# A change to a kernel

A Trainium2 kernel in raw Bass. Each change is traced through the code before it is run; then its result is given, and at the end why.

## The inputs

From the reference program:

~~~python
D_MODEL = 1024
BATCH = 1
SEQ = 256
DEPTH = 1
DEC_BATCH = 1
DEC_SEQ = 2048
PAST_LEN = 256
GRID_W = 64
CONV_DIM = 512
CONV_WIDTH = 31
N_HEADS = 8
QK_NOPE = 64
QK_ROPE = 32
V_DIM = 64
Q_LORA = 256
KV_LORA = 128
N_EXPERTS = 16
EXPERT_FF = 512
EC_FACTOR = 2
ROPE_BASE = 10000.0
Q_BLOCK = 128
EPS = 1e-6
IN_SIZES = (2 * CONV_DIM, Q_LORA, KV_LORA, QK_ROPE, 2 * D_MODEL)
IN_COLS = sum(IN_SIZES)
IN_SPLITS = tuple(int(s) for s in np.cumsum(IN_SIZES)[:-1])
kernel_name = 'hybrid_conformer_mla_ec_moe_diffusion_step'
~~~

The reference program's inputs, by name, type and shape:

~~~text
x_prompt: float32 [1, 256, 1024]
x_sample: float32 [1, 2048, 1024]
cache_ckv: float32 [1, 1, 256, 128]
cache_kpe: float32 [1, 1, 256, 32]
c: float32 [1, 1024]
c_ctx: float32 [1024]
w_ada: float32 [1, 1024, 6144]
b_ada: float32 [1, 6144]
norm1: float32 [1, 1024]
w_in: float32 [1, 1024, 3488]
conv_dw: float32 [1, 31, 512]
conv_dw_b: float32 [1, 512]
conv_ln_g: float32 [1, 512]
conv_ln_b: float32 [1, 512]
w_conv_out: float32 [1, 512, 1024]
q_norm: float32 [1, 256]
w_qb: float32 [1, 256, 768]
kv_norm: float32 [1, 128]
w_kvb: float32 [1, 128, 1024]
w_o_mla: float32 [1, 512, 1024]
w_out: float32 [1, 1024, 1024]
norm2: float32 [1, 1024]
w_router: float32 [1, 1024, 16]
w_e_gate: float32 [1, 16, 1024, 512]
w_e_up: float32 [1, 16, 1024, 512]
w_e_down: float32 [1, 16, 512, 1024]
final_norm: float32 [1024]
~~~

## The kernel

This version passes the check below. Parts that the changes do not touch are left out, as marked.

~~~python
from contextlib import ExitStack
import numpy as np
import concourse.bass as bass
from concourse import mybir
F32 = mybir.dt.float32
F32R = mybir.dt.float32r
U32 = mybir.dt.uint32
ACT = mybir.ActivationFunctionType
ALU = mybir.AluOpType
AX = mybir.AxisListType
P = 128
D = 1024
KD = D // P
S = 2048
PR = 256
T = S + PR
PAST = 256
KEYS = PAST + T
# ... lines 19 to 22 left out
CT = CONV // P
TAPS = 31
PAD = TAPS // 2
H = 8
NOPE, ROPE, DV = 64, 32, 64
HQ = NOPE + ROPE
# ... lines 29 to 38 left out
SM_SCALE = float(HQ) ** -0.5
# ... lines 40 to 47 left out
class Scope:
# ... lines 49 to 55 left out
    def sem(self, name):
        sem = self.ctx.enter_context(self.nc.semaphore(f"{self.tag}_{name}"))
        self.numbers.append(sem.num)
        return sem
    def sems(self, name, n):
        return [self.sem(f"{name}{k}") for k in range(n)]
# ... lines 62 to 73 left out
def front_phase(nc, t, hT_hi, hT_lo, ident, silu, kept):
    AU = 16
    NBL = len(BLOCKS)
    PAIRS = T // P // 2
    VS = S + 2 * PAD
    VW = VS + PR + 2 * PAD
    CW = VS + PR
    KINDS = ["m"] * 4 + (["a", "b"] + ["g"] * 4) * CT
    J = len(KINDS)
    FRONT_OUT = [(j, b) for b in range(NBL) for j in range(2)]
# ... lines 84 to 89 stand in the diff
        raw = p.sb("raw", [P, KD, P])
        w_hi, w_lo = p.sb("w_hi", [P, 2, KD, P], F32R), p.sb("w_lo", [P, 2, KD, P], F32R)
        r1 = p.sb("r1", [P, VW + CW])
        r2 = p.sb("r2", [P, (PO + 2) * BLK])
        wm = p.sb("wm", [P, 2, 2, BLK])
        mrow = p.sb("mrow", [P, BLK])
        dw = p.sb("dw", [P, CT, TAPS + 1])
# ... lines 97 to 113 left out
        wa_ld, raw_ld = p.sems("wa_ld", 3), p.sem("raw_ld")
# ... lines 115 to 118 left out
        stage_st, conv_st = p.sems("stage_st", PO), p.sem("conv_st")
# ... lines 120 to 132 left out
        with nc.Block() as block:
# ... lines 134 to 194 left out
            def _(act):
# ... lines 196 to 228 left out
                def store(n):
# ... lines 230 to 232 left out
                    if KINDS[j] == "g":
                        g = GATES.index(j)
# ... lines 235 to 260 left out
                for j in range(2, J):
                    if KINDS[j] == "a":
                        split_hi(j + 1)
                        c = pair_index(j)
                        for b, (tok, size) in enumerate(BLOCKS):
# ... lines 266 to 271 left out
                    elif KINDS[j] in "mg":
# ... lines 273 to 282 left out
            def _(pe):
# ... lines 284 to 316 left out
                def row_unit(n):
                    g, k, half = n // 16, n % 16 // 2, n % 2
                    pe.wait_ge(wm_ld[n % 2], 16 * (n // 2) + 16)
                    if g and k == 0:
                        pe.wait_ge(row_done, 4)
                    for i in range(2):
                        q = 2 * half + i
                        mm = pe.matmul(acc[32 * q:32 * q + 2, :], silu[:, k], wm[:, n % 2, i], start=(k == 0), stop=(k == KD - 1))
                    mm.then_inc(row_mm, 1)
# ... lines 326 to 340 left out
                for n, (j, b) in enumerate(FRONT_OUT):
# ... lines 342 to 345 left out
                for j in range(2, J):
# ... lines 347 to 360 left out
                            mm = passes(pb[:, q % 2], j + 1, b)
                            mm.then_inc(b_done, 1)
                            if b == NBL - 1:
                                pe.wait_ge(b_done, q + 1)
                                pe.sem_inc(tile_done, 1)
                    elif KINDS[j] in "mg":
                        pe.wait_ge(lo_done, j + 1)
# ... lines 368 to 375 stand in the diff
                    dve.wait_ge(hi_done, j + 1)
                    dve.tensor_tensor(w_lo[:, j % 2], raw[:], w_hi[:, j % 2].bitcast(F32), ALU.subtract).then_inc(lo_done, 1)
                def normalise(q):
                    dve.wait_ge(sq_done, 2 * q + 2)
                    dve.tensor_scalar(meansq[:, q % 2], sumsq[:, q % 2], 1.0 / D, EPS, ALU.mult, ALU.add).then_inc(ms_done, 1)
                    dve.wait_ge(root_done, q + 1)
                    dve.reciprocal(rstd[:, q % 2], root[:, q % 2]).then_inc(rstd_done, 1)
# ... lines 383 to 386 left out
                def evacuate(q):
# ... lines 388 to 394 left out
                    for m in range(4):
                        dve.wait_ge(xhi_done, 4 * q + m + 1)
                        dve.tensor_tensor(hT_lo[:, 2 * m:2 * m + 2, tok:tok + 256], tp[:, m].rearrange("p (k n) -> p k n", k=2),
                                          hT_hi[:, 2 * m:2 * m + 2, tok:tok + 256].bitcast(F32), ALU.subtract
# ... lines 399 to 435 left out
                def add_rows(g):
                    dve.wait_ge(row_mm, 16 * g + 16)
                    dve.wait_ge(brow_ld, 64 * g + 64)
                    for q in range(4):
                        part = slice(32 * q, 32 * q + 2)
                        dve.tensor_tensor(mrow[part, :], acc[part, :], mrow[part, :], ALU.add).then_inc(row_done, 1)
# ... lines 442 to 459 left out
                for j in range(2, J):
# ... lines 461 to 464 left out
                        for b in range(NBL):
                            if b == NBL - 1:
                                split_lo(j + 2)
                            product(c, b)
                    elif KINDS[j] in "mg":
                        if j + 1 < J:
# ... lines 471 to 480 stand in the diff
    TILES = [n // P for _, n in BLOCKS]
    OUT = []
    for b in range(NBL):
        OUT += [(b, "v", i) for i in range(4)] + [(b, "k", i) for i in range(4)]
        for i in range(2):
            OUT += [(b, "n", 2 * i), (b, "n", 2 * i + 1), (b, "r", i)] + ([(b, "p", i)] if b < NB else [])
    AT = {o: n for n, o in enumerate(OUT)}
# ... lines 488 to 494 left out
    with ExitStack() as ctx:
# ... lines 496 to 503 left out
        wq, wk, wv = p.sb("wq", [P, 2, 8 * P]), p.sb("wk", [P, H * NOPE]), p.sb("wv", [P, H * DV])
# ... lines 505 to 515 left out
        lat_ld, gain_ld, cached_ld, kr_ld = p.sems("lat_ld", RING), p.sem("gain_ld"), p.sem("cached_ld"), p.sem("kr_ld")
        wq_ld, wk_ld, wv_ld, trig_ld = p.sem("wq_ld"), p.sem("wk_ld"), p.sem("wv_ld"), p.sem("trig_ld")
        side_st, kpe_st = p.sem("side_st"), p.sem("kpe_st")
        sa_st, sd_st = p.sems("sa_st", SA), p.sems("sd_st", SD)
# ... lines 520 to 526 left out
        with nc.Block() as block:
            @block.sync
            def _(sp):
                def load(b):
                    tok, n = BLOCKS[b]
                    if b >= RING:
                        sp.wait_ge(qlo_done, b - RING + 1)
                        sp.wait_ge(clo_done, b - RING + 1)
                    sp.dma_start(lat[:, b % RING, :, 0:n], t["misc"][0:3 * P, tok:tok + n].rearrange("(k p) n -> p k n", p=P)
                                 ).then_inc(lat_ld[b % RING], 16)
                def store(o):
                    b, kind, i = o
                    tok, n = BLOCKS[b]
                    if kind == "r":
                        s = ROTATED.index(o)
                        sp.wait_ge(rope_done, s + 1)
                        sp.dma_start(t["qr"][i * P:(i + 1) * P, tok:tok + n], sd[:, s % SD, 0:n]).then_inc(sd_st[s % SD], 16)
                        return
                    s = STAGED.index(o)
                    sp.wait_ge(taken, TAKES.index(o) + 1)
                    if kind == "k":
                        dst, n = t["k"][i * P:(i + 1) * P, b * BLK:(b + 1) * BLK], BLK
                    else:
                        dst = t["qn"][i * P:(i + 1) * P, tok:tok + n]
                    sp.dma_start(dst, sa[:, s % SA, 0:n]).then_inc(sa_st[s % SA], 16)
                load(0)
# ... lines 553 to 557 left out
                load(1)
                sp.dma_start(cos[:], t["cos"]).then_inc(trig_ld, 16)
                sp.dma_start(sin[:], t["sin"]).then_inc(trig_ld, 16)
                for b in range(NB):
                    rows = slice(b * ROPE, (b + 1) * ROPE)
                    sp.dma_start(kx[rows, :], t["misc"][3 * P:3 * P + ROPE, b * BLK:(b + 1) * BLK]).then_inc(kr_ld, 16)
                    sp.dma_start(kp[rows, :], t["misc"][3 * P + ROPE:3 * P + 2 * ROPE, b * BLK:(b + 1) * BLK]).then_inc(kr_ld, 16)
                    sp.dma_start(kcos[rows, :], t["cos"][0:ROPE, b * BLK:(b + 1) * BLK]).then_inc(kr_ld, 16)
                    sp.dma_start(ksin[rows, :], t["sin"][0:ROPE, b * BLK:(b + 1) * BLK]).then_inc(kr_ld, 16)
                sp.dma_start(t["kpe"][:, 0:PAST], t["cache_kpe"]).then_inc(side_st, 16)
                sp.dma_start(t["kpe"][:, PAST + S:], t["misc"][3 * P:3 * P + ROPE, S:]).then_inc(side_st, 16)
                sp.dma_start(t["new_kpe"], t["misc"][3 * P:3 * P + ROPE, S:]).then_inc(side_st, 16)
                for b in range(NBL):
                    if b + RING < NBL:
                        load(b + RING)
                    if b == 2:
                        sp.wait_ge(kpe_part, 3)
                        for r in range(NB):
                            sp.dma_start(t["kpe"][:, PAST + r * BLK:PAST + (r + 1) * BLK], kx[r * ROPE:(r + 1) * ROPE, :]
# ... lines 577 to 589 left out
            def _(act):
# ... lines 591 to 607 left out
                def take(o):
# ... lines 609 to 611 left out
                    if kind == "v":
                        act.activation(V[:, :, 4 * b + i, :], po[:, n % PO].rearrange("p (h d) -> p h d", h=H), ACT.Copy
                                       ).then_inc(taken, 1)
                    else:
                        s, size = STAGED.index(o), BLK if kind == "k" else BLOCKS[b][1]
# ... lines 617 to 645 left out
            def _(pe):
                def sums(b):
                    pe.wait_ge(sq_done, b + 1)
                    wait(pe, root_done, 2 * b)
                    for i in range(TILES[b]):
                        cols = slice(i * P, (i + 1) * P)
# ... lines 652 to 658 left out
                def spread(b):
                    n = BLOCKS[b][1]
                    wait(pe, norm_done, 3 * b)
                    for x, kind in enumerate((1, 0)):
                        pe.wait_ge(diag_done, 8 * b + TILES[b] * (x + 1))
                        pe.matmul(bc[:, kind, 0:n], ones, diag[:, kind, 0:n], start=True, stop=True).then_inc(bc_done, 1)
                def project(o):
# ... lines 666 to 668 left out
                    if n >= PO:
                        before = OUT[n - PO]
                        if before[1] in "rp":
                            pe.wait_ge(turned_done, ROPES.index(before) + 1)
                        else:
                            pe.wait_ge(taken, TAKES.index(before) + 1)
                    if kind == "v":
                        keys = slice((4 * b + i) * P, (4 * b + i + 1) * P)
# ... lines 677 to 679 left out
                    elif kind == "k":
                        keys, m = slice(b * BLK, (b + 1) * BLK), slice(i * P, (i + 1) * P)
# ... lines 682 to 684 left out
                    else:
                        at = {"n": 4 * (i // 2) + i % 2, "r": 4 * i + 2, "p": 4 * i + 3}[kind]
                        m = slice(at * P, (at + 1) * P)
# ... lines 688 to 717 left out
            def _(pool):
# ... lines 719 to 721 left out
                pool.tensor_tensor(ckv_lo[:, 0:PAST], cached[:], ckv_hi[:, 0:PAST].bitcast(F32), ALU.subtract).then_inc(cached_lo, 1)
                pool.wait_ge(wv_split, 1)
                pool.tensor_tensor(wv_lo[:], wv[:], wv_hi[:].bitcast(F32), ALU.subtract).then_inc(wv_done, 1)
                pool.wait_ge(wk_split, 1)
                pool.tensor_tensor(wk_lo[:], wk[:], wk_hi[:].bitcast(F32), ALU.subtract).then_inc(wk_done, 1)
                def low(b):
                    tok, n = BLOCKS[b]
                    cols = slice(PAST + tok, PAST + tok + n)
                    pool.wait_ge(chi_done, b + 1)
                    pool.tensor_tensor(ckv_lo[:, cols], lat[:, b % RING, 2, 0:n], ckv_hi[:, cols].bitcast(F32), ALU.subtract
# ... lines 732 to 742 left out
            def _(dve):
# ... lines 744 to 759 left out
                def low(b):
                    tok, n = BLOCKS[b]
                    dve.wait_ge(qhi_done, b + 1)
                    dve.tensor_tensor(qn_lo[:, :, tok:tok + n], lat[:, b % RING, 0:2, 0:n],
                                      qn_hi[:, :, tok:tok + n].bitcast(F32), ALU.subtract).then_inc(qlo_done, 1)
                def rotate(b, i):
                    o = (b, "r", i)
                    tok, n = BLOCKS[b]
                    s, first, at = ROTATED.index(o), ROPES.index(o), AT[o]
# ... lines 769 to 775 left out
                    cols = slice(tok, tok + n)
# ... lines 777 to 787 left out
                for k in range(2):
                    dve.wait_ge(wq_split, k + 1)
                    dve.tensor_tensor(wq_lo[:, k], wq[:, k], wq_hi[:, k].bitcast(F32), ALU.subtract).then_inc(wq_done, 1)
# ... lines 791 to 798 left out
def attention_phase(nc, t, V, ident, raw, c_ld, room, other, wc_hi, wc_lo, wo_hi, wo_lo):
    NS = 9
    STEPS = [(h, b, c) for h in range(H) for b in range(NB + 1) for c in range(NS if b < NB else 1)]
    G = len(STEPS)
    PER = G // H
# ... lines 804 to 806 left out
    PIECES = 8
    KC, QC = KEYS // 4, T // 4
    AT = {4 + 5 * r // 2: r for r in range(PIECES)}
    FIRST = (0, 4, 1, 2, 3, 5, 6, 7)
# ... lines 811 to 826 left out
    with ExitStack() as ctx:
        p = Scope(nc, ctx, "at")
        q_hi = [room[0:HQ + 1, 0:T], other[0:HQ + 1, 0:T]]
        q_lo = [room[0:HQ, T:2 * T], p.sb("q_lo1", [HQ, T], F32R)]
        k_hi = [room[0:HQ + 1, 2 * T:2 * T + KEYS], other[0:HQ + 1, T:T + KEYS]]
        k_lo = [room[0:HQ, 2 * T + KEYS:2 * T + 2 * KEYS], p.sb("k_lo1", [HQ, KEYS], F32R)]
# ... lines 833 to 835 left out
        raw_k, raw_q = raw[0:HQ, 0:KEYS], raw[0:HQ, KEYS:KEYS + T]
        w = p.sb("w", [P, NW, 2, BLK])
        part = p.sb("part", [P, 2, 2, BLK])
        ones = p.sb("ones", [P, DV])
        o = p.sb("o", [P, 2, BLK])
        mpart, mfin = p.sb("mpart", [P, 4, NS]), p.sb("mfin", [P, 4])
        sc = p.ps("sc", [P, 4, BLK])
# ... lines 843 to 854 stand in the diff
        LOADS = [(h, l - 4) for h, l in SPLITS]
        def weight(i):
            hi, lo = (wc_hi, wc_lo) if i < CT else (wo_hi, wo_lo)
            return hi[:, i % CT], lo[:, i % CT]
        def piece(u, r, rows):
            if r < 4:
                c = slice(r * KC, (r + 1) * KC)
# ... lines 862 to 867 stand in the diff
            bank = sc[:, 2 + half] if m < LA and m % 2 else mx[:, half]
            return bank.rearrange("p (q n) -> p q n", n=256)
        FULL = [0]
        for g in range(G):
            FULL.append(FULL[-1] + (STEPS[g][1] < NB))
# ... lines 873 to 884 stand in the diff
                    h, b = j // BH, j % BH
                    tok, n = BLOCKS[b]
                    sp.wait_ge(o_done, j + 1)
                    for half in range(2):
                        at, rows = tok + half * n // 2, half * DV
                        sp.dma_start(t["o"][h * DV:(h + 1) * DV, at:at + n // 2], o[rows:rows + DV, j % 2, 0:n // 2]
                                     ).then_inc(o_st[j % 2], 16)
                        if h < H - 1:
                            sp.dma_start(t["sums"][h:h + 1, at:at + n // 2], o[rows:rows + 1, j % 2, 256:256 + n // 2]
                                         ).then_inc(o_st[j % 2], 16)
                def stored(s, j):
                    blocks = [i for i in range(j + 1) if i % 2 == s]
                    return sum(64 if i < BH * (H - 1) else 32 for i in blocks)
                def load_sums(h):
                    for s in range(2):
                        sp.wait_ge(o_st[s], stored(s, BH * h + BH - 1))
                    sp.dma_start(sums[:], t["sums"][h].rearrange("(p n) -> p n", p=P)).then_inc(sums_ld, 16)
                def store_inverse(h):
# ... lines 903 to 918 stand in the diff
                        load_conv()
                    for b in range(BH):
                        store(BH * h + b)
                        if h and b == 1:
                            store_inverse(h - 1)
                    if h < H - 1:
                        load_sums(h)
                for s in range(2):
                    sp.wait_ge(o_st[s], stored(s, BH * H - 1))
                sp.wait_ge(inv_st, 16 * (H - 1))
# ... lines 929 to 938 stand in the diff
                    if j >= BH * (H - 1):
                        return
                    act.wait_ge(sum_mm, j + 1)
                    wait(act, o_st[j % 2], 64 * (j // 2))
                    act.activation(o[:, j % 2], acc[:, j % 2], ACT.Copy).then_inc(o_done, 1)
                act.wait_ge(kpe_ld, 16)
                for r in FIRST:
                    split(0, r, slice(0, HQ))
                act.activation(k_hi[1][NOPE:HQ, :], raw_k[NOPE:HQ, :], ACT.Copy).then_inc(kpe_hi, 1)
                for g, (h, b, c) in enumerate(STEPS):
# ... lines 949 to 961 left out
                    if l in AT and h + 1 < H:
                        split(h + 1, AT[l])
                    if (h, l) in LOADS:
                        i = LOADS.index((h, l))
                        wait(act, w_lo_done, i)
                        act.dma_start(wraw[:], t["w_conv_out" if i < CT else "w_o"][:, i % CT]).then_inc(w_ld, 16)
                    if (h, l) in SPLITS:
                        i = SPLITS.index((h, l))
                        act.wait_ge(w_ld, 16 * i + 16)
                        act.activation(weight(i)[0], wraw[:], ACT.Copy).then_inc(w_hi_done, 1)
                for g in (G - 2, G - 1):
                    if is_last(g):
# ... lines 974 to 979 stand in the diff
                        pool.wait_ge(w_hi_done, i + 1)
                        hi, lo = weight(i)
                        pool.tensor_tensor(lo, wraw[:], hi.bitcast(F32), ALU.subtract).then_inc(w_lo_done, 1)
                    if not joins(g):
                        continue
                    j, n = block_of(g), BLOCKS[b][1]
# ... lines 986 to 996 left out
            def _(pe):
                def scores(g):
                    h, b, c = STEPS[g]
                    u, (tok, n) = h % 2, BLOCKS[b]
                    wait(pe, exp_done, g - 1)
                    if g == 1:
                        for half in range(2):
# ... lines 1004 to 1013 stand in the diff
                        pe.matmul(bank, k_hi[u][:, keys], q_hi[u][:, tok:tok + n], start=True, stop=False)
                        pe.matmul(bank, k_lo[u][:, keys], q_hi[u][0:HQ, tok:tok + n], start=False, stop=False)
                        mm = pe.matmul(bank, k_hi[u][0:HQ, keys], q_lo[u][:, tok:tok + n], start=False, stop=True)
                    mm.then_inc(s_mm, 1)
                def turn_max(j):
                    pe.wait_ge(mfin_done, j + 1)
                    for q in range(BLOCKS[j % BH][1] // P):
                        mm = pe.transpose(mx[0:1, 1, q * P:(q + 1) * P], mfin[:, q:q + 1], ident[:])
                    mm.then_inc(tr_done, 1)
                def max_products(m):
# ... lines 1024 to 1030 stand in the diff
                        if half == 0:
                            wait(pe, red_done[0], m - 1 if m < LA else m)
                        else:
                            wait(pe, red_done[1], FULL[m - 1] if 0 < m < LA else FULL[m])
                            wait(pe, row_done, block_of(m))
                        for i in range(2):
                            at = tok + (2 * half + i) * P
                            mm = pe.matmul(max_bank(m, half)[:, i, :], q_hi[u][0:HQ, at:at + P], k_hi[u][0:HQ, k0:k0 + 256],
                                           start=True, stop=True)
                        mm.then_inc(m_mm[half], 1)
                def values(g):
# ... lines 1042 to 1046 left out
                    for k in range(2):
                        for half in range(2):
                            mm = pe.matmul(acc[half * DV:(half + 1) * DV, j % 2, 0:n], V[:, h, key_tiles(b, c) + k, :],
# ... lines 1050 to 1081 left out
                        turn_max(block_of(late - 1))
                    if g:
                        values(g - 1)
                    if late < G and turn:
                        max_products(late)
                values(G - 2)
                values(G - 1)
# ... lines 1089 to 1095 stand in the diff
                    h, b, c = STEPS[m]
                    halves = 2 if b < NB else 1
                    for half in range(halves):
                        dve.wait_ge(m_mm[half], m + 1 if half == 0 else FULL[m + 1])
                        dve.tensor_reduce(mpart[:, 2 * half:2 * half + 2, c], max_bank(m, half), AX.X, ALU.max
                                          ).then_inc(red_done[half], 1)
                    if is_last(m):
# ... lines 1103 to 1106 left out
                def write_row(j):
                    tok, n = BLOCKS[j % BH]
                    dve.wait_ge(tr_done, j + 1)
                    dve.tensor_scalar(q_hi[j // BH % 2][HQ:HQ + 1, tok:tok + n], mx[0:1, 1, 0:n], -1.0, None, ALU.mult
# ... lines 1111 to 1130 left out
                def divide(j):
                    dve.wait_ge(sum_mm, j + 1)
                    first = BH * (H - 1)
# ... lines 1134 to 1137 left out
                    wait(dve, o_st[j % 2], sum(64 if i < first else 32 for i in before))
                    dve.tensor_tensor(o[:, j % 2, 0:256], acc[:, j % 2, 0:256], divisor[:], ALU.mult).then_inc(o_done, 1)
                dve.memset(ones[:], 1.0).then_inc(const_done, 1)
                for u in range(2):
                    dve.memset(k_hi[u][HQ:HQ + 1, :].bitcast(F32), 1.0).then_inc(const_done, 1)
                for m in range(LA):
# ... lines 1144 to 1154 stand in the diff
                    if m < G:
                        reduce_max(m)
                for g in range(0, G, 2):
                    ahead(g + LA)
                    for i in (g - 2, g - 1):
                        if i >= 0:
                            add(i)
                    ahead(g + 1 + LA)
                    for i in (g - 2, g - 1):
                        if i >= PER * (H - 1) and is_last(i):
                            divide(block_of(i))
                    for i in (g, g + 1):
# ... lines 1167 to 1169 left out
                        if i % PER in AT and h + 1 < H:
                            split(h + 1, AT[i % PER])
# ... lines 1172 to 1176 left out
def mix_phase(nc, t, raw, c_ld, m_ld, wc_hi, wc_lo, wo_hi, wo_lo, w1_hi, w1_lo):
# ... lines 1178 to 1180 left out
    with ExitStack() as ctx:
# ... lines 1182 to 1194 left out
        g_ld, mix_st = p.sems("g_ld", GRING), p.sems("mix_st", MRING)
# ... lines 1196 to 1218 left out
        with nc.Block() as block:
            @block.sync
            def _(sp):
# ... lines 1222 to 1226 left out
                def load_o(b):
# ... lines 1228 to 1233 left out
                    for h in range(H - 1):
# ... lines 1235 to 1277 left out
            def _(pool):
# ... lines 1279 to 1281 left out
                def low(b, x, hi, lo, high, done, used):
                    n = BLOCKS[b][1]
                    wait(pool, mm_done, used)
                    for k in range(2 if b == 0 and lo is o_lo else CT):
                        pool.wait_ge(high, CT * b + k + 1)
                        pool.tensor_tensor(lo[:, k, 0:n], x[:, k, 0:n], hi[:, k, 0:n].bitcast(F32), ALU.subtract).then_inc(done, 1)
                def scale(b):
                    n = BLOCKS[b][1]
                    pool.wait_ge(o_ld, 16 * b + 16)
                    pool.wait_ge(inv_ld, 16 * (H - 1) * (b + 1))
# ... lines 1292 to 1301 left out
                for b in range(NBL):
# ... lines 1303 to 1315 left out
                    if b < W1:
                        pool.wait_ge(w1_hi_done, b + 1)
                        pool.tensor_tensor(w1_lo[:, b], w1_raw[:], w1_hi[:, b].bitcast(F32), ALU.subtract).then_inc(w1_lo_done, 1)
# ... lines 1319 to 1366 left out
            def _(dve):
# ... lines 1368 to 1382 left out
                def first_o():
                    dve.wait_ge(o_ld, 16)
                    dve.wait_ge(inv_ld, 16 * (H - 1))
# ... lines 1386 to 1388 left out
                    for k in (2, 3):
                        dve.wait_ge(o_hi_done, k + 1)
                        dve.tensor_tensor(o_lo[:, k], o[:, k], o_hi[:, k].bitcast(F32), ALU.subtract).then_inc(first_low, 1)
                def center(b):
                    n = BLOCKS[b][1]
                    dve.wait_ge(mean_mm, b + 1)
                    for k in range(CT):
                        dve.tensor_tensor(c[:, b % 2, k, 0:n], c[:, b % 2, k, 0:n], mean[:, 0:n], ALU.subtract).then_inc(cent_done, 1)
# ... lines 1397 to 1412 left out
                for i in range(2 * M * NBL):
# ... lines 1414 to 1418 left out
                    if b + 1 < NBL:
                        if r == 5 + late:
                            center(b + 1)
                        elif r == 13 + late // 2:
# ... lines 1423 to 1426 left out
            def _(pe):
                def average(b, out, src, tiles, done):
                    n = BLOCKS[b][1]
                    for k in range(tiles):
                        mm = pe.matmul(out[:, 0:n], mean_w, src[:, k, 0:n], start=(k == 0), stop=(k == tiles - 1))
# ... lines 1432 to 1450 left out
                for i in range(2 * M * NBL):
# ... lines 1452 to 1456 left out
                    if b + 1 < NBL:
                        if r == 4 + late:
                            means(b + 1)
                        elif r == 11 + late // 2:
                            variances(b + 1)
                    wait(pe, gated, i - RING + 1)
                    cols = slice(m * P, (m + 1) * P)
                    w, x = ((wo_hi, wo_lo), (o_hi, o_lo)) if r < M else ((wc_hi, wc_lo), (c_hi, c_lo))
                    for k in range(CT):
                        if r == 0:
                            wait_o(pe, o_lo_done, first_low, b, k)
                        elif r == M:
                            pe.wait_ge(c_lo_done, CT * b + k + 1)
                        for q, (a, e) in enumerate(((0, 0), (1, 0), (0, 1))):
# ... lines 1471 to 1473 left out
def out_phase(nc, t, affT, ident, raw, m_ld, w1_hi, w1_lo):
    PAIRS = T // P // 2
    with ExitStack() as ctx:
# ... lines 1477 to 1497 left out
        at = p.ps("at", [E, 2, P])
        raw_at = [wraw[:, 0], wraw[:, 1], y[:, 0], y[:, 1], hT[:, 0].rearrange("p k n -> p (k n)"),
                  hT[:, 1].rearrange("p k n -> p (k n)")]
        w_ld, wr_ld = p.sems("w_ld", KD - W1), p.sem("wr_ld")
        rows_ld = p.sem("rows_ld")
        x_ld, x2_st, h_st = p.sems("x_ld", 2), p.sems("x2_st", 2), p.sems("h_st", 2)
        w_hi_done, w_lo_done = p.sem("w_hi_done"), p.sems("w_lo_done", 2)
# ... lines 1505 to 1523 left out
        with nc.Block() as block:
# ... lines 1525 to 1609 left out
            def _(pool):
                for k in range(0, KD - W1, 2):
                    pool.wait_ge(w_hi_done, k + 1)
                    pool.tensor_tensor(w2_lo[:, k], raw_at[k], w2_hi[:, k].bitcast(F32), ALU.subtract).then_inc(w_lo_done[0], 1)
# ... lines 1614 to 1622 left out
            def _(dve):
                def split_m(i, slot):
                    dve.wait_ge(m_hi_done, i + 1)
                    dve.tensor_tensor(m_lo[:, slot], m_raw[slot], m_hi[:, slot].bitcast(F32), ALU.subtract
                                      ).then_inc(m_lo_done, 1)
                split_m(0, 0)
                for k in range(1, KD - W1, 2):
                    dve.wait_ge(w_hi_done, k + 1)
                    dve.tensor_tensor(w2_lo[:, k], raw_at[k], w2_hi[:, k].bitcast(F32), ALU.subtract).then_inc(w_lo_done[1], 1)
# ... lines 1632 to 1720 left out
def topk_phase(nc, t, affT, tab, pos, ident):
# ... lines 1722 to 1724 left out
    with ExitStack() as ctx:
        p = Scope(nc, ctx, "tk")
        aff, left = p.sb("aff", [P, CAP]), p.sb("left", [P, CAP])
        val, at = p.sb("val", [P, CAP]), p.sb("at", [P, CAP], U32)
# ... lines 1729 to 1734 left out
        same, before, group0 = p.sb("same", [P, P]), p.sb("before", [P, P]), p.sb("group0", [P, 1])
# ... lines 1736 to 1751 left out
        with nc.Block() as block:
            @block.sync
            def _(sp):
                for g in range(GR):
                    sp.dma_start(aff[g * E:(g + 1) * E, :], affT[:, g * CAP:(g + 1) * CAP]).then_inc(ld, 16)
                for dst, src in ((bits, "rank_bits"), (same, "rank_same"), (before, "rank_before"), (group0, "rank_group0"),
                                 (slot, "rank_slot"), (base, "rank_base"), (ones, "rank_ones")):
                    sp.dma_start(dst[:], t[src]).then_inc(ld, 16)
# ... lines 1760 to 1763 left out
            def _(dve):
                done = [0]
                def rank_round(r, src, dst, top, where, n):
                    cols = slice(8 * r, 8 * r + 8)
                    done[0] += 1
                    wait(dve, cut_done, done[0] - 1)
                    dve.max(top[:, cols], src).then_inc(max_done, 1)
                    dve.wait_ge(max_done, done[0])
                    dve.max_index(where[:, cols], top[:, cols], src).then_inc(at_done, 1)
                    dve.wait_ge(at_done, done[0])
                    dve.match_replace(dst, top[:, cols], src, -1.0).then_inc(cut_done, 1)
# ... lines 1775 to 1815 left out
                tail_step(n_eq[:], n_ge[:], n_gt[:], ALU.subtract, op=dve.tensor_tensor)
                dve.wait_ge(sums_done, 1)
                tail_step(room[:], total[:, 1:2], -1.0, float(CAP), ALU.mult, ALU.add, op=dve.tensor_scalar)
                tail_step(take[:], room[:], total[:, 2:3], 0.0, ALU.subtract, ALU.max, op=dve.tensor_scalar)
# ... lines 1820 to 1834 left out
                tail_step(pos[:], groups[:], begun[:], ALU.subtract, op=dve.tensor_tensor)
# ... lines 1836 to 1863 left out
def moe_phase(nc, t, tab, pos, ident):
# ... lines 1865 to 1868 left out
    with ExitStack() as ctx:
# ... lines 1870 to 1882 left out
        py, y3 = p.ps("py", [P, 2, D]), p.ps("y3", [P, QD])
        gate_ld = p.sem("gate_ld")
        gu_ld, d_ld = p.sems("gu_ld", 2), p.sems("d_ld", M)
        ghi_done, glo_done, dhi_done, dlo_done = (p.sem(n) for n in ("ghi_done", "glo_done", "dhi_done", "dlo_done"))
        pick_done, pick_s_done, xg_ld, y_st = p.sem("pick_done"), p.sem("pick_s_done"), p.sems("xg_ld", 3), p.sems("y_st", 3)
# ... lines 1888 to 1892 left out
        tab_ld = p.sems("tab_ld", 5)
# ... lines 1894 to 1908 left out
        with nc.Block() as block:
            @block.sync
            def _(sp):
# ... lines 1912 to 1916 left out
                def load(e, u, first, last):
                    for m in range(M):
                        q = M * e + m
                        if first and m == 2:
                            load_gates()
                        if not (first and m < 2):
                            sp.wait_ge(glo_done, q - 1)
                        sp.dma_start(raw_gu[:, m % 2], t["w_gate_up"][bass.ds(q, 1)].rearrange("o p g k n -> (o p) g k n")
                                     ).then_inc(gu_ld[m % 2], 16)
                        if not first:
                            sp.wait_ge(d_mm, q - 3)
                        sp.dma_start(raw_d[:, m], t["w_down"][bass.ds(q * P, P), :]).then_inc(d_ld[m], 16)
                pairs(sp, load)
            @block.gpsimd
            def _(pool):
                def gather(e, u):
                    pool.wait_ge(pick_done, e + 1)
                    pool.sem_inc(may_issue, 1)
                    for i, (_, n) in enumerate(SL):
# ... lines 1936 to 1948 left out
                def split_gu(q, slot):
                    pool.wait_ge(ghi_done, q + 1)
                    pool.tensor_tensor(gu_lo[:, slot], raw_gu[:, slot], gu_hi[:, slot].bitcast(F32), ALU.subtract
# ... lines 1952 to 2013 left out
            def _(dve):
# ... lines 2015 to 2027 left out
                def x_lo_part(e, i, half, u):
                    at0, n = SL[i]
                    dve.wait_ge(xhi_done, 6 * e + 2 * i + half + 1)
                    part = (slice(None), u, slice(4 * half, 4 * half + 4), slice(at0, at0 + n))
                    dve.tensor_tensor(x_lo[part], bank[half][:, 0:4 * n].rearrange("p (k n) -> p k n", k=4),
                                      x_hi[part].bitcast(F32), ALU.subtract).then_inc(xlo_done, 1)
# ... lines 2034 to 2048 left out
                def expert(e, u, first, last):
                    for m in range(M):
# ... lines 2051 to 2056 left out
                        dve.tensor_tensor(d_lo[:, slot], raw_d[:, m], d_hi[:, slot].bitcast(F32), ALU.subtract
# ... lines 2058 to 2066 left out
                        dve.tensor_tensor(h_lo[:, slot], hid[:, slot, 0:CAP], h_hi[:, slot].bitcast(F32), ALU.subtract
# ... lines 2068 to 2076 left out
            def _(pe):
# ... lines 2078 to 2091 left out
                def down_prompt(slot, piece):
                    for g in range(4):
                        mm = pe.matmul(y3[g * CAPP:(g + 1) * CAPP, :], hid[:, slot, CAP:TOK], raw_d[:, piece, g * QD:(g + 1) * QD],
                                       start=(piece == 0), stop=(piece == M - 1), skip_group_check=True)
# ... lines 2096 to 2101 left out
                def expert(e, u, first, last):
                    for m in range(M):
                        q, slot = M * e + m, m % 2
                        pe.wait_ge(glo_done, q + 1)
                        for g in range(2):
                            if m == 0:
                                pe.wait_ge(xlo_done, 6 * e + 6)
                            elif m > 1 and not last:
# ... lines 2110 to 2139 left out
def final_phase(nc, t):
    U = 6
    with ExitStack() as ctx:
# ... lines 2143 to 2146 left out
        x_ld, y_st, norm_ld = p.sems("x_ld", U), p.sems("y_st", U), p.sem("norm_ld")
# ... lines 2148 to 2150 left out
        with nc.Block() as block:
            @block.sync
            def _(sp):
                sp.dma_start(norm[:], t["final_norm"].partition_broadcast(P)).then_inc(norm_ld, 16)
                def load(i):
                    for u in range(U):
                        wait(sp, y_done, U * i + u - U + 1)
                        sp.dma_start(x[:, u], t["x2"][bass.ds((U * i + u) * P, P), :]).then_inc(x_ld[u], 16)
                steps(sp, N, load)
# ... lines 2160 to 2195 left out
def program(nc, t, upto=99):
    with ExitStack() as ctx:
# ... lines 2198 to 2206 left out
        with ExitStack() as hold:
            raw = hold.enter_context(nc.sbuf_tensor("raw", [P, KEYS + T], F32))
            c_ld, m_ld = ([hold.enter_context(nc.semaphore(f"{name}{k}")) for k in range(2)] for name in ("c_ld", "m_ld"))
            other = hold.enter_context(nc.sbuf_tensor("other", [P, 2 * KEYS], F32R))
            w1_hi, w1_lo = (other[:, i * W1 * D:(i + 1) * W1 * D].rearrange("p (k d) -> p k d", d=D) for i in range(2))
            with ExitStack() as split:
                room = split.enter_context(nc.sbuf_tensor("room", [P, 2 * T + 2 * KEYS], F32R))
                wc_hi = split.enter_context(nc.sbuf_tensor("wc_hi", [P, CT, D], F32R))
                wc_lo = split.enter_context(nc.sbuf_tensor("wc_lo", [P, CT, D], F32R))
                wo_hi, wo_lo = (room[:, i * CT * D:(i + 1) * CT * D].rearrange("p (k d) -> p k d", d=D) for i in range(2))
                with ExitStack() as values:
                    V = values.enter_context(nc.sbuf_tensor("V", [P, H, KEYS // P, DV], F32))
# ... lines 2219 to 2231 left out
SCRATCH = {
    "mod": [2, ADA], "gates": [2 * D, T], "misc": [4 * P, T], "conv": [CONV, T],
    "qn": [H * NOPE, T], "qr": [H * ROPE, T], "k": [H * NOPE, KEYS], "kpe": [ROPE, KEYS], "o": [H * DV, T],
    "sums": [H, T], "inverse": [H, T], "ranked": [S * E, 2], "mixed": [D, T], "x2": [T, D], "h2": [T, D],
}
def rotary_constants():
    half = ROPE // 2
    freq = np.float32(10000.0) ** (-np.arange(0, half, 2, dtype=np.float32) / np.float32(half))
    n = np.arange(S)
    at = np.stack([n // 64, n % 64]).astype(np.float32)
    d = np.arange(ROPE)
# ... lines 2243 to 2249 left out
    same = expert[:, None] == expert[None, :]
# ... lines 2251 to 2257 left out
def laid_out(i):
# ... lines 2259 to 2263 left out
    GATE = QA + QL + KVL + ROPE
    cos, sin, partner = rotary_constants()
    k_rope = w_in[:, :, GATE - ROPE:GATE].transpose(1, 0, 2)
# ... lines 2267 to 2270 left out
    w_qb = i["w_qb"][0].reshape(2, P, H, HQ).transpose(1, 0, 2, 3)
    w_q = []
    for four in range(2):
        heads = w_qb[:, :, 4 * four:4 * four + 4]
        rope = heads[..., NOPE:]
        w_q += [heads[..., 0:NOPE].reshape(P, 2, 2 * P), rope.reshape(P, 2, P), rope[..., partner].reshape(P, 2, P)]
    w_kvb = i["w_kvb"][0].reshape(P, H, NOPE + DV)
    w_gate_up = np.stack([i["w_e_gate"][0], i["w_e_up"][0]]).reshape(2, E, KD, P, FF // P, P)
    w_gate_up = w_gate_up.transpose(1, 4, 3, 0, 2, 5).reshape(E * FF // P, P, 2, KD, P)
    a = {
# ... lines 2281 to 2283 left out
        "w_q": np.concatenate(w_q, -1), "w_k": w_kvb[:, :, 0:NOPE].reshape(P, H * NOPE),
# ... lines 2285 to 2290 left out
        "w_v": w_kvb[:, :, NOPE:].reshape(P, H * DV),
# ... lines 2292 to 2304 left out
OUTS = {"y": [T, D], "new_ckv": [KVL, PR], "new_kpe": [ROPE, PR]}
# ... lines 2306 to 2314 left out
def kernel(**inputs):
# ... lines 2316 to 2322 left out
    return (y[S:].reshape(1, PR, D), y[:S].reshape(1, S, D),
            np.ascontiguousarray(np.asarray(got["new_ckv"]).T).reshape(1, 1, PR, KVL),
            np.ascontiguousarray(np.asarray(got["new_kpe"]).T).reshape(1, 1, PR, ROPE))
~~~

## The check

Each version is built for the chip and then run in the instruction-level simulator with its race detector on. The run must end, and the outputs must be finite and agree with the reference within bounds. A version can fail by a data race, a semaphore race, a deadlock, NaN or inf, wrong values, a read of memory that it has not written, or a refusal by the build. The simulator fills memory that was never written with NaN and refuses most reads of bytes that still belong to an earlier tile.

## Change 1, to the kernel above

~~~diff
--- before.py
+++ after.py
@@ -84,6 +84,7 @@
     OUT = FRONT_OUT + [(j, b) for j in range(2, J) if KINDS[j] in "mg" for b in range(NBL)]
     AT = {jb: n for n, jb in enumerate(OUT)}
     GATES = [j for j in range(J) if KINDS[j] == "g"]
+    ROWS = [min(3 * g, 2 * g + 4, 32) for g in range(len(GATES) + 1)]
     PO = 3
     with ExitStack() as ctx:
         p = Scope(nc, ctx, "fr")
@@ -368,8 +369,9 @@
                         for b in range(NBL):
                             single(j, b)
                         if KINDS[j] == "g":
-                            for n in range(2):
-                                row_unit(2 * GATES.index(j) + n)
+                            g = GATES.index(j)
+                            for n in range(ROWS[g], ROWS[g + 1]):
+                                row_unit(n)
             @block.vector
             def _(dve):
                 def split_lo(j):
@@ -471,10 +473,12 @@
                             split_lo(j + 1)
                         if KINDS[j] == "g":
                             g = GATES.index(j)
+                            if g == ROWS.index(16):
+                                add_rows(0)
+                            elif g == ROWS.index(32):
+                                add_rows(1)
                             for w in range(8 * (g % 4), min(8 * (g % 4) + 8, TAPS)):
                                 tap(g // 4, w)
-                            if g % 8 == 7:
-                                add_rows(g // 8)
 def latents_phase(nc, t, V, ident, raw, room, other, wc_hi, wc_lo):
     NBL = len(BLOCKS)
     RING, PO, SA, SD = 2, 5, 4, 2
@@ -843,12 +847,13 @@
         mx = p.ps("mx", [P, 2, BLK])
         acc = p.ps("acc", [P, 2, BLK])
         k_ld, q_ld, kpe_ld, o_st = p.sem("k_ld"), p.sem("q_ld"), p.sem("kpe_ld"), p.sems("o_st", 2)
-        hi_piece, lo_piece, kpe_hi, kpe_lo = (p.sem(n) for n in ("hi_piece", "lo_piece", "kpe_hi", "kpe_lo"))
+        hi_piece, lo_piece, lo_first, kpe_hi, kpe_lo = (p.sem(n) for n in ("hi_piece", "lo_piece", "lo_first", "kpe_hi", "kpe_lo"))
         s_mm, exp_done, pv_mm, sum_mm = (p.sem(n) for n in ("s_mm", "exp_done", "pv_mm", "sum_mm"))
         add_d, add_p = p.sem("add_d"), p.sem("add_p")
         m_mm, red_done = p.sems("m_mm", 2), p.sems("red_done", 2)
         mfin_done, tr_done, row_done = (p.sem(n) for n in ("mfin_done", "tr_done", "row_done"))
         o_done, const_done = p.sem("o_done"), p.sem("const_done")
+        first_ld = p.sems("first_ld", PIECES)
         sums_ld, inv_done, inv_st, div_done = (p.sem(n) for n in ("sums_ld", "inv_done", "inv_st", "div_done"))
         w_ld, w_hi_done, w_lo_done = p.sem("w_ld"), p.sem("w_hi_done"), p.sem("w_lo_done")
         SPLITS = [(h, 30) for h in range(1, 5)] + [(H - 1, 6 + 6 * k) for k in range(CT)]
@@ -862,6 +867,10 @@
                 return raw_k[rows, c], k_hi[u][rows, c], k_lo[u][rows, c]
             c = slice((r - 4) * QC, (r - 3) * QC)
             return raw_q[:, c], q_hi[u][0:HQ, c], q_lo[u][:, c]
+        def pieces(b, c):
+            if b:
+                return PIECES
+            return max(2, FIRST.index(((key_tiles(b, c) + 2) * P - 1) // KC) + 1)
         def key_tiles(b, c):
             return 2 * c if b < NB else (PAST + S) // P
         def max_bank(m, half):
@@ -873,12 +882,21 @@
         with nc.Block() as block:
             @block.sync
             def _(sp):
+                def load_first():
+                    for r in FIRST:
+                        if r < 4:
+                            c = slice(r * KC, (r + 1) * KC)
+                            sp.dma_start(raw_k[0:NOPE, c], t["k"][0:NOPE, c]).then_inc(first_ld[r], 16)
+                        else:
+                            c = slice((r - 4) * QC, (r - 3) * QC)
+                            sp.dma_start(raw_q[0:NOPE, c], t["qn"][0:NOPE, c]).then_inc(first_ld[r], 16)
+                            sp.dma_start(raw_q[NOPE:HQ, c], t["qr"][0:ROPE, c]).then_inc(first_ld[r], 16)
                 def load(h):
-                    if h:
-                        sp.wait_ge(lo_piece, PIECES * (h - 1) + 4)
+                    if h > 1:
+                        sp.wait_ge(lo_piece, PIECES * (h - 2) + 4)
                     sp.dma_start(raw_k[0:NOPE, :], t["k"][h * NOPE:(h + 1) * NOPE, :]).then_inc(k_ld, 16)
-                    if h:
-                        sp.wait_ge(lo_piece, PIECES * h)
+                    if h > 1:
+                        sp.wait_ge(lo_piece, PIECES * (h - 1))
                     sp.dma_start(raw_q[0:NOPE, :], t["qn"][h * NOPE:(h + 1) * NOPE, :]).then_inc(q_ld, 16)
                     sp.dma_start(raw_q[NOPE:HQ, :], t["qr"][h * ROPE:(h + 1) * ROPE, :]).then_inc(q_ld, 16)
                 def store(j):
@@ -903,16 +921,17 @@
                     sp.wait_ge(inv_done, h + 1)
                     sp.dma_start(t["inverse"][h].rearrange("(p n) -> p n", p=P), inverse[:]).then_inc(inv_st, 16)
                 def load_conv():
-                    sp.wait_ge(lo_piece, PIECES * H)
+                    sp.wait_ge(lo_piece, PIECES * (H - 1))
                     sp.wait_ge(kpe_lo, 1)
                     for s in range(2):
                         sp.dma_start(raw[:, s * 2 * D:(s + 1) * 2 * D].rearrange("p (k n) -> p k n", k=CT),
                                      t["conv"][:, s * BLK:(s + 1) * BLK].rearrange("(k p) n -> p k n", p=P)).then_inc(c_ld[s], 16)
                 sp.dma_start(raw_k[NOPE:HQ, :], t["kpe"]).then_inc(kpe_ld, 16)
-                load(0)
+                load_first()
                 for h in range(H):
                     if h + 1 < H:
                         if h == 0:
+                            sp.wait_ge(lo_first, PIECES)
                             sp.wait_ge(kpe_lo, 1)
                         load(h + 1)
                     if h == H - 1:
@@ -929,10 +948,12 @@
             @block.scalar
             def _(act):
                 def split(h, r, rows=slice(0, NOPE)):
-                    if r < 4:
-                        act.wait_ge(k_ld, 16 * h + 16)
+                    if h == 0:
+                        act.wait_ge(first_ld[r], 16 if r < 4 else 32)
+                    elif r < 4:
+                        act.wait_ge(k_ld, 16 * h)
                     else:
-                        act.wait_ge(q_ld, 32 * h + 32)
+                        act.wait_ge(q_ld, 32 * h)
                     src, hi, _ = piece(h % 2, r, rows)
                     act.activation(hi, src, ACT.Copy).then_inc(hi_piece, 1)
                 def take_out(j):
@@ -974,6 +995,15 @@
                         take_out(block_of(g))
             @block.gpsimd
             def _(pool):
+                for i, r in enumerate(FIRST):
+                    pool.wait_ge(hi_piece, i + 1)
+                    src, hi, lo = piece(0, r, slice(0, HQ))
+                    pool.tensor_tensor(lo, src, hi.bitcast(F32), ALU.subtract).then_inc(lo_first, 1)
+                pool.wait_ge(lo_first, PIECES)
+                pool.wait_ge(kpe_hi, 1)
+                pool.tensor_tensor(k_lo[1][NOPE:HQ, :], raw_k[NOPE:HQ, :], k_hi[1][NOPE:HQ, :].bitcast(F32), ALU.subtract
+                                   ).then_inc(kpe_lo, 1)
+                pool.wait_ge(kpe_lo, 1)
                 for g, (h, b, c) in enumerate(STEPS):
                     if (h, g % PER) in SPLITS:
                         i = SPLITS.index((h, g % PER))
@@ -1004,10 +1034,12 @@
                             pe.wait_ge(red_done[half], LA)
                     if c == 0:
                         pe.wait_ge(row_done, block_of(g) + 1)
-                        if b == 0:
-                            pe.wait_ge(lo_piece, PIECES * h + PIECES)
+                        if b == 0 and h:
+                            pe.wait_ge(lo_piece, PIECES * h)
                             if h == 1:
                                 pe.wait_ge(kpe_lo, 1)
+                    if h == 0 and b < 2:
+                        pe.wait_ge(lo_first, pieces(b, c))
                     for k in range(2):
                         keys = slice((key_tiles(b, c) + k) * P, (key_tiles(b, c) + k + 1) * P)
                         bank = sc[:, 2 * (g % 2) + k, 0:n]
@@ -1024,7 +1056,7 @@
                     h, b, c = STEPS[m]
                     u, tok = h % 2, BLOCKS[b][0]
                     k0 = key_tiles(b, c) * P
-                    pe.wait_ge(hi_piece, PIECES * h + PIECES)
+                    pe.wait_ge(hi_piece, PIECES * h + (PIECES if h else pieces(b, c)))
                     if h == 1 and b == 0 and c == 0:
                         pe.wait_ge(kpe_hi, 1)
                     for half in range(2 if b < NB else 1):
@@ -1089,7 +1121,7 @@
             @block.vector
             def _(dve):
                 def split(h, r, rows=slice(0, NOPE)):
-                    dve.wait_ge(hi_piece, PIECES * h + (r if h else FIRST.index(r)) + 1)
+                    dve.wait_ge(hi_piece, PIECES * h + r + 1)
                     src, hi, lo = piece(h % 2, r, rows)
                     dve.tensor_tensor(lo, src, hi.bitcast(F32), ALU.subtract).then_inc(lo_piece, 1)
                 def reduce_max(m):
@@ -1144,11 +1176,6 @@
                     if STEPS[m][2] == 0 and m:
                         write_row(block_of(m) - 1)
                     reduce_max(m)
-                    if m < PIECES:
-                        split(0, FIRST[m], slice(0, HQ))
-                dve.wait_ge(kpe_hi, 1)
-                dve.tensor_tensor(k_lo[1][NOPE:HQ, :], raw_k[NOPE:HQ, :], k_hi[1][NOPE:HQ, :].bitcast(F32), ALU.subtract
-                                  ).then_inc(kpe_lo, 1)
                 def ahead(m):
                     if m <= G and (m == G or STEPS[m][2] == 0):
                         write_row(block_of(m - 1))
~~~

### Trace

1. The hunks, in order.
   - Front: a new list `ROWS`.
   - Front, tensor queue: the gate tile runs `row_unit(ROWS[g])` up to `ROWS[g+1]-1`, instead of two units. This touches PSUM `acc`, SBUF `wm`, and semaphores `wm_ld`, `row_mm` and `row_done`.
   - Front, vector queue: `add_rows` moves ahead of the taps (`mrow`, `acc`, `brow_ld`).
   - Attention: new semaphores `lo_first` and `first_ld` x8, and a new function `pieces`.
   - Attention, sync: `load_first`, with counts shifted by one head in `load` and `load_conv`, and a wait on `lo_first`.
   - Attention, scalar: load waits of `split`.
   - Attention, gpsimd: head 0's low parts and `k_lo[1]` rows 64..95.
   - Attention, tensor: waits in `scores` and `max_products`.
   - Attention, vector: head 0's splits and the `kpe_lo` instruction are removed.

2. `ROWS` values. CT = 512/128 = 4, so there are 16 gates and the list has 17 entries: 0,3,6,9,12,14,16,18,20,22,24,26,28,30,32,32,32. Both 16 and 32 occur, with `ROWS.index(16)` = 6 and `ROWS.index(32)` = 14. The ranges are contiguous: gate 0 runs units 0..2, gate 5 runs 14,15, gate 6 runs 16,17, gate 13 runs 30,31, and gates 14 and 15 run none. All 32 units run once, in order, so `n%2` and `16*(n//2)+16` keep their meaning.

3. Can the tensor queue and vector queue block each other at unit 16? Unit 16 has g=1, k=0 and waits `row_done` 4. The vector queue gives it by `add_rows(0)` at gate 6, after `split_lo(j+1)`, waiting `row_mm` 16. Unit 15 ran in gate 5, before that point on the tensor queue. Gate 6's own products need `lo_done, j+1`, produced one tile earlier. The `row_done` wait therefore depends only on earlier tensor work, and there is no cycle. `add_rows(1)` at gate 14 waits `row_mm` 32, and unit 31 is in gate 13. No instruction writes `acc` after that.

4. Is `acc` overwritten while it is read? Unit 16 is the first with `start` in the second group, and it waits for all four adds of group 0. The second group's adds wait for `row_mm` 32. The two engines never share the bank unordered, so the bank collision the Trainium skill describes is kept away.

5. Do the `wm` loads keep up? Old demand after gate g was 2g+2 units; the new demand is up to 2g+6, four units more. The loads and their guards are in left-out lines and the diff does not change them. If they run as a stream gated only by `row_mm`, the new order is served. If each pair were tied to its gate's weight load, the lead could block. The printed lines do not decide this; it stays a residual risk. The same holds for the second `brow_ld` at 128, needed at gate 14 instead of gate 15.

6. First loads in attention. `load_first` puts each piece on its own semaphore: 16 for a k piece and 32 for a q piece (two DMAs). The scalar queue waits `16 if r < 4 else 32`, and `kpe_ld` 16 comes before the loop, so rows 64..95 of `raw_k` are present. KC = 640 and QC = 576. Four k pieces cover 2560 columns and four q pieces 2304, which is all of `raw_k` and `raw_q`. No partial DMA count can satisfy the wait.

7. Gpsimd part. The scalar queue splits in `FIRST` order, incrementing `hi_piece`; gpsimd waits `i + 1` in the same order, so it never reads an unwritten `hi`. Operands are SBUF only, as gpsimd requires: `raw`, `room`, `other`, `k_lo[1]`. For k the rows are 0:96; for q, `raw_q[:, c]`, `q_hi[0][0:96]` and `q_lo[0]` also have 96 rows. The `kpe_lo` instruction starts all three operands at partition 64 and waits `kpe_hi` 1. Its reads come from the scalar engine and a DMA, so no cross-core gpsimd dependence arises.

8. Is `pieces` large enough? For block 0, queries 0..511 lie in q piece 4 (0..575), second in `FIRST`. The last keys are as follows.
   - c=0: 255, giving 2. c=1: 511, giving 2.
   - c=2: 767 lies in piece 1, giving 3. c=4: 1279, giving 3.
   - c=5: 1535 lies in piece 2, giving 4.
   - c=7: 2047 and c=8: 2303 lie in piece 3, giving 5.

   Steps straddling a boundary, such as keys 512..767, need pieces 0, 1 and 4, and count 3 has exactly those. For b > 0 the count is 8. `scores` waits `lo_first` for b 0 and 1; blocks 2..4 follow on the same queue after 8 was seen. `max_products` waits the same count on `hi_piece`, for all blocks of head 0.

9. Did the old wait on `lo_piece` also cover the ones row? `k_hi[0]` row 96 is written by a vector memset, and `scores(0)` reads HQ+1 rows. It still waits `row_done` 1, from `write_row(0)`, which follows the memsets on the vector queue. The Trainium skill calls that queue strict FIFO, and the increment is attached to the later instruction. The row 96 write of `q_hi` is the same instruction, so the coverage remains.

10. Shifted counts. `lo_piece` now counts heads 1..7.
    - `load(1)` is preceded by `lo_first` 8 and `kpe_lo` 1, so every reader of head 0's raw is done: scalar reads precede through `hi_piece`, and gpsimd reads by its own increments.
    - `load(2)` waits 4, then 8, which is head 1. `load(7)` waits 44, then 48, which is head 6.
    - `load_conv` waits 56 = 7*8, the last piece of head 7, and `kpe_lo`.
    - On the scalar queue head 1 waits `k_ld` 16 and `q_ld` 32, the first loads on those semaphores; head 7 waits 112 and 224.
    - The tensor queue waits 8*h at h>0, for h=7 56. These agree.

11. Vector `split` at h >= 1 waits `8*h + r + 1`. Head 0 still adds 8 to `hi_piece`, and later heads go in r order through `AT`, so the counts match.

12. Can the start deadlock? The sync queue issues kpe and the eight pieces with no wait. The scalar queue splits all without needing tensor work. Gpsimd finishes lows, then enters its step loop. The tensor queue's first maxima need `hi_piece`, and the vector reductions no longer depend on splits. Sync's wait on `lo_first` comes before `store(0)`, but gpsimd's prologue needs no store. No cycle appears.

13. Later reuse: head 2's vector splits overwrite `k_lo[0]`, written by gpsimd. The tensor queue read head 0 after its `lo_first` waits, which reach 8 from block 1 on, and that write precedes those reads. The guard that orders head 2's write after head 0's reads is not altered. Rows 64..95 are not rewritten by those splits, and `k_lo[1]` rows 0..63 and 64..95 belong to different writers on disjoint partitions. The tensor queue waits `kpe_lo` at h=1.

14. Semaphores: nine more in attention, roughly forty-odd in that phase against the 256 on the core, of which some are reserved, so there is room. No SBUF or PSUM allocation grows.

15. Weighing. The riskiest new access is the tensor read of `k_lo[0]` and `q_lo[0]` after a partial `lo_first`, closed by `pe.wait_ge(lo_first, pieces(b, c))` with the counts of step 8. The unresolved place is the unseen issue order of `wm` and `brow` loads in step 5, which could give only a hang. No printed line shows a fault, so the forecast is a pass.

Verdict before the run: it passes the check (chance of passing: 84 in 100).

### Result

The version passed the check. It also gave the right result on a Trainium2 chip.

## Why change 1 passed

A near version failed with a data race:

~~~text
RaceCondition: Serialization hazard (Pool instruction with Q7 core 4 reading SBUF partitions 64-79 then Pool instruction with Q7 core 0 reading SBUF partitions 64-79): the earlier instruction is Pool instruction #92 and engine Pool is only synchronized with Pool instructions through #84 when the current instruction issues; two Q7 cores both reading, or both writing, the same 16 SBUF partitions at the same time can corrupt data and hang the Pool engine (seen on trn2 hardware). Make the Pool engine wait for the earlier instruction's completion before it issues the current one.
Earlier instruction:
[cut]
~~~

From that version to this one:

~~~diff
--- before.py
+++ after.py
@@ -1000,7 +1000,9 @@
                     src, hi, lo = piece(0, r, slice(0, HQ))
                     pool.tensor_tensor(lo, src, hi.bitcast(F32), ALU.subtract).then_inc(lo_first, 1)
+                pool.wait_ge(lo_first, PIECES)
                 pool.wait_ge(kpe_hi, 1)
                 pool.tensor_tensor(k_lo[1][NOPE:HQ, :], raw_k[NOPE:HQ, :], k_hi[1][NOPE:HQ, :].bitcast(F32), ALU.subtract
                                    ).then_inc(kpe_lo, 1)
+                pool.wait_ge(kpe_lo, 1)
                 for g, (h, b, c) in enumerate(STEPS):
                     if (h, g % PER) in SPLITS:
~~~

The riskiest place is the Pool prologue. The eight subtractions use operands whose rows start at partition 0 (`piece(0, r, slice(0, HQ))`), so partitions 64 to 79 belong to Q7 core 4. The next instruction works on `[NOPE:HQ, :]`, which starts at partition 64; counted from that start, core 0 reads partitions 64 to 79. The message names exactly this: core 4 reading 64-79, then core 0 reading 64-79.

The rule, from the message, is that the Pool engine must wait for the earlier instruction's completion. The GPSIMD page supports the ground: consecutive Pool instructions are no barrier between the cores.

In the passing version `pool.wait_ge(lo_first, PIECES)` supplies that wait: `lo_first` reaches 8 only when all eight subtractions have completed. The near version has no such line; its `pool.wait_ge(kpe_hi, 1)` waits only on the scalar engine's copy.

The second added line, `pool.wait_ge(kpe_lo, 1)`, makes the instruction that starts at partition 64 complete before the step loop's Pool instructions, among them the subtraction on `wraw`. What it prevents alone is not run. The message shows only the first pair.

Before the change this subtraction ran on the vector engine, so the Pool pair did not exist.

The trace in hindsight. The forecast was right, but the place most likely to break was closed by a wrong reason. Step 7 is false: "so no cross-core gpsimd dependence arises". The operands start at partition 64 while the eight before start at partition 0, so cores 4 and 0 both read partitions 64 to 79; only `pool.wait_ge(lo_first, PIECES)` orders them, and the trace never names that wait.

Step 15 names a different access as riskiest. Steps 2, 8 and 10 recount correctly.

Step 5 rested on left-out load lines, and step 13 partly on an unprinted guard; the result settles both doubts for this version, as well as the second `brow_ld` count.

To carry over. When work moves to the Pool engine, compare the start partitions of each Pool instruction with those of the earlier Pool instructions not yet waited for, not just the one before: if they differ and both instructions read, or both write, shared partitions, look for a Pool wait that covers the earlier one's completion, or an explicit drain, even when both only read there.
